# A change to a kernel

A Trainium2 kernel in Tile. Each change is traced through the code before it is run; then its result is given, and at the end why.

## The reference

~~~python
import numpy as np
def setup_inputs():
    B, N = 8, 2176
    return {
        "a": np.random.randn(B, N, N).astype(np.float32),
        "b": np.random.randn(B, N, N).astype(np.float32),
    }
def reference(a, b):
    prod = np.matmul(a, b)
    traces = np.diagonal(prod, axis1=1, axis2=2).sum(axis=-1)
    return traces.astype(np.float32)
import numpy as _np_drawn
_drawn = setup_inputs
def setup_inputs():
    _np_drawn.random.seed(228853995)
    return _drawn()
~~~

## The kernel

This version passes the check below.

~~~python
from contextlib import ExitStack
import concourse.bass as bass
import concourse.tile as tile
from concourse import mybir
from concourse._compat import with_exitstack
class Counted:
    def __init__(self, nc, name):
        self.sem, self.count = nc.alloc_semaphore(name), 0
    def by(self, ins, n=1):
        ins.then_inc(self.sem, n)
        self.count += n
        return self.count
@with_exitstack
def kernel_body(
    ctx: ExitStack,
    tc: tile.TileContext,
    a: bass.AP,
    b: bass.AP,
    out: bass.AP,
):
    nc = tc.nc
    P = 128
    BATCH, N, N2 = a.shape
    assert N == N2 and N % P == 0
    NT = N // P
    SIX, FIVE = 6, 5
    TWICE = 2 * SIX
    assert TWICE + FIVE == NT
    LAST = BATCH - 1
    bf16 = mybir.dt.bfloat16
    f32 = mybir.dt.float32
    MUL, ADD = mybir.AluOpType.mult, mybir.AluOpType.add
    SLOTS = 3
    HALF = 8 * P
    const = ctx.enter_context(tc.tile_pool(name="const", bufs=1))
    big = ctx.enter_context(tc.tile_pool(name="big", bufs=1))
    psum = ctx.enter_context(tc.tile_pool(name="psum", bufs=1, space=bass.MemoryType.PSUM))
    at = big.tile([P, NT, N], bf16, tag="at")
    a_six = big.tile([P, TWICE, N], bf16, tag="a_six")
    b_six = big.tile([P, TWICE, N], bf16, tag="b_six")
    five = big.tile([P, FIVE, N], bf16, tag="five")
    identity32 = const.tile([P, P], f32, tag="identity32")
    identity16 = const.tile([P, P], bf16, tag="identity16")
    ones = const.tile([P, 1], f32, tag="ones")
    sums = const.tile([P, 2 * LAST], f32, tag="sums")
    late = const.tile([P, 8], f32, tag="late")
    diagonal = const.tile([P, P], bf16, tag="diagonal")
    result = const.tile([P, BATCH], f32, tag="result")
    slots = [psum.tile([P, 8, P], f32, tag=f"aT{k}", name=f"aT{k}") for k in range(SLOTS)]
    trace_ps = psum.tile([P, P], f32, tag="trace")
    total = psum.tile([1, 2 * LAST + 1], f32, tag="total")
    groups = [(0, SIX), (SIX * P, SIX), (TWICE * P, FIVE)]
    def tiles_of(rows, start, m):
        words = rows.bitcast(f32)
        dst = at[:, :, start:start + P * m].rearrange("q v (p r) -> q v p r", r=m)
        pairs, singles = [], []
        for first, bm in groups:
            v = first // P
            if bm % 2 == 0:
                for t in range(bm // 2):
                    pairs.append((v + 2 * t, first // 2 + t, bm // 2))
            else:
                singles += [(v + r, first + r, bm) for r in range(bm)]
        for v, c0, step in pairs:
            yield (
                [(f32, r, words[:, r, c0:c0 + step * (P - 1) + 1:step]) for r in range(m)],
                dst[:, v:v + 2, :, :],
                lambda ps: ps[:, 0:m, :].bitcast(bf16).rearrange("q r (p s) -> q s p r", s=2),
            )
        each = 16 // m
        for at0 in range(0, len(singles), each):
            some = singles[at0:at0 + each]
            yield (
                [
                    (bf16, n * m + r, rows[:, r, c0:c0 + step * (P - 1) + 1:step])
                    for n, (_, c0, step) in enumerate(some) for r in range(m)
                ],
                dst[:, some[0][0]:some[0][0] + len(some), :, :],
                lambda ps, k=len(some): ps.bitcast(bf16).rearrange("q a b -> q (a b)")[
                    :, 0:k * m * P
                ].rearrange("q (n r p) -> q n p r", r=m, p=P),
            )
    six_tiles = [
        t for g in range(2)
        for t in tiles_of(a_six[:, g * SIX:(g + 1) * SIX, :], g * SIX * P, SIX)
    ]
    five_tiles = list(tiles_of(five, TWICE * P, FIVE))
    tiles = five_tiles + six_tiles
    EACH, HEAD = len(tiles), len(five_tiles)
    NECK = HEAD + len(six_tiles) // 2
    on_vector = [n for n in range(EACH) if n % 4 == 3]
    on_scalar = [n for n in range(EACH) if n % 4 != 3]
    def flat(t):
        return t.rearrange("p r k -> p (r k)")
    def six(src):
        return src[0:TWICE * P, :].rearrange("(g p r) k -> p g (r k)", g=2, r=SIX)
    def rows_of(src, start, m, r0, r1):
        return src[start:start + P * m, :].rearrange("(p r) k -> p (r k)", r=m)[:, r0 * N:r1 * N]
    by_twos = "p (g r) k -> p g (r k)"
    def last_b(v):
        if v < TWICE:
            return b_six[:, v, :]
        return five[:, v - TWICE, :]
    class Piece:
        def __init__(self, v0, v1, lo=0, hi=N):
            self.v0, self.v1, self.lo, self.hi = v0, v1, lo, hi
            t, base = (b_six, 0) if v0 < TWICE else (five, TWICE)
            start, m = next((s, m) for s, m in groups if s <= v0 * P < s + m * P)
            r0, r1 = v0 - start // P, v1 - start // P
            assert r1 <= m and (v1 - v0 == 1 or (lo, hi) == (0, N))
            self.dst = flat(t[:, v0 - base:v1 - base, :])[:, lo:hi + (v1 - v0 - 1) * N]
            src = b[LAST, start:start + P * m, :].rearrange("(p r) k -> p (r k)", r=m)
            self.src = src[:, r0 * N + lo:(r1 - 1) * N + hi]
    pieces = [
        Piece(TWICE, NT), Piece(0, 6), Piece(6, 8), Piece(8, 9), Piece(9, 10), Piece(10, 11),
        Piece(11, 12, 6 * P, N), Piece(11, 12, 2 * P, 6 * P), Piece(11, 12, 0, 2 * P),
    ]
    shares = [
        (0, FIVE * N, 0), (0, 3 * N, 7), (0, 0, 7), (0, 0, 6), (0, N, 6), (HALF, N, 2),
        (6 * P, 11 * P, 0), (0, 0, 0), (0, 0, 0),
    ]
    words = flat(b_six[:, 0:2, :].bitcast(f32))
    nc.scalar.dma_start(out=words, in_=rows_of(a[0], TWICE * P, FIVE, 0, 1))
    nc.scalar.copy(out=five[:, 0, :], in_=words)
    with tc.tile_critical(no_gpsimd_drain=True):
        def counted(name):
            return Counted(nc, name)
        unread = nc.alloc_semaphore("unread")
        d_a6, d_a5, d_b6, d_b5 = (counted(f"load_{x}") for x in ("a6", "a5", "b6", "b5"))
        d_a12 = counted("load_a12")
        d_late = [counted(f"late{n}") for n in range(len(pieces))]
        zeros, ready = counted("zeros"), counted("ready")
        moved, made = nc.alloc_semaphore("moved"), nc.alloc_semaphore("made")
        free = [nc.alloc_semaphore(f"free{k}") for k in range(SLOTS)]
        scalar_done, vector_done = counted("scalar_done"), counted("vector_done")
        product, early, added = counted("product"), counted("early"), counted("added")
        parts, summed, resulted = counted("parts"), counted("summed"), counted("resulted")
        stored, issued = counted("stored"), counted("issued")
        sp = nc.sync
        for n in range(BATCH):
            sp.wait_ge(d_a5.sem, 16 * (n + 1))
            sp.sem_inc(moved)
            sp.wait_ge(d_a6.sem, 16 * (n + 1))
            sp.sem_inc(moved)
            if n == LAST:
                sp.wait_ge(d_a12.sem, 16)
            sp.sem_inc(moved)
        gp = nc.gpsimd
        def fetch(count, dst, src):
            count.by(gp.dma_start(out=dst, in_=src), 16)
        for n in range(BATCH):
            if n == 0:
                fetch(d_a5, flat(five[:, 1:, :]), rows_of(a[0], TWICE * P, FIVE, 1, FIVE))
                fetch(d_a6, a_six.rearrange(by_twos, g=2), six(a[0]))
                tc.wait_critical_data_deps()
                gp.wait_ge(zeros.sem, 2)
                for t in (identity32, identity16):
                    ready.by(gp.affine_select(
                        out=t, in_=t, compare_op=mybir.AluOpType.not_equal, fill=1.0, base=0,
                        pattern=[[-1, P]], channel_multiplier=1,
                    ))
            else:
                gp.wait_ge(product.sem, 2 * n - 1)
                fetch(d_a5, flat(five), rows_of(a[n], TWICE * P, FIVE, 0, FIVE))
                gp.wait_ge(made, EACH * n)
                if n < LAST:
                    fetch(d_a6, a_six.rearrange(by_twos, g=2), six(a[n]))
                else:
                    for g, load in enumerate((d_a6, d_a12)):
                        fetch(
                            load, flat(a_six[:, g * SIX:(g + 1) * SIX, :]),
                            rows_of(a[n], g * SIX * P, SIX, 0, SIX),
                        )
            gp.wait_ge(made, EACH * n + HEAD)
            if n < LAST:
                fetch(d_b5, flat(five), rows_of(b[n], TWICE * P, FIVE, 0, FIVE))
                if n:
                    gp.wait_ge(product.sem, 2 * n)
                fetch(d_b6, b_six.rearrange(by_twos, g=2), six(b[n]))
                continue
            for k, piece in enumerate(pieces):
                if k == 1:
                    gp.wait_ge(product.sem, 2 * n)
                fetch(d_late[k], piece.dst, piece.src)
        for _ in range(20):
            gp.sem_inc(unread)
        gp.drain()
        pe = nc.tensor
        pe.wait_ge(ready.sem, 3)
        for k in range(SLOTS):
            pe.sem_inc(free[k])
        with pe.Fori(0, BATCH):
            for n, (moves, _, _) in enumerate(tiles):
                if n in (0, HEAD, NECK):
                    pe.wait_ge(moved, 1).then_inc(moved, -1)
                ps = slots[n % SLOTS]
                pe.wait_ge(free[n % SLOTS], 1).then_inc(free[n % SLOTS], -1)
                for dtype, place, src in moves:
                    if dtype == f32:
                        last = pe.transpose(ps[:, place, :], src, identity32)
                    else:
                        ps16 = ps.bitcast(bf16).rearrange("q a b -> q (a b)")
                        last = pe.transpose(ps16[:, place * P:(place + 1) * P], src, identity16)
                last.then_inc(made, 1)
        pe.wait_ge(product.sem, 2 * LAST)
        early.by(pe.matmul(total[:, 0:2 * LAST], ones, sums, start=True, stop=True))
        pe.wait_ge(scalar_done.sem, BATCH)
        pe.wait_ge(vector_done.sem, BATCH)
        work = []
        for k, (piece, (lo, hi, more)) in enumerate(zip(pieces, shares)):
            mine = []
            for v in range(piece.v0, piece.v1):
                row = last_b(v)
                for c in range(piece.lo, piece.hi, P):
                    if not lo <= (v - piece.v0) * N + c < hi:
                        mine.append((k, at[:, v, c:c + P], row[:, c:c + P]))
            work += mine
            if more:
                x = at[:, TWICE - 1, :]
                work += [(k, x[:, 0:P], x[:, 0:4 * P])] * more
        waited, real = -1, [w for w in work if w[2].shape[-1] == P]
        for w in work:
            k, x, y = w
            if k != waited:
                pe.wait_ge(d_late[k].sem, 16)
                waited = k
            if y.shape[-1] == P:
                ins = pe.matmul(trace_ps, x, y, start=w is real[0], stop=w is real[-1])
            else:
                pe.matmul(slots[0][:, 0:4, :], x, y, start=True, stop=True)
        added.by(ins)
        act = nc.scalar
        for n in range(BATCH):
            for t in on_scalar:
                _, dst, view = tiles[t]
                if t == on_scalar[0] and n:
                    act.wait_ge(product.sem, 2 * n)
                act.wait_ge(made, EACH * n + t + 1)
                ins = act.copy(out=dst, in_=view(slots[t % SLOTS]))
                if t != on_scalar[-1]:
                    ins.then_inc(free[t % SLOTS], 1)
                else:
                    scalar_done.by(ins)
        dve = nc.vector
        ready.by(dve.memset(ones, 1.0))
        for t in (identity32, identity16):
            zeros.by(dve.memset(t, 0.0))
        def multiply_reduce(x, y, acc, out=None):
            return dve.tensor_tensor_reduce(
                out=x if out is None else out, in0=x, in1=y, scale=1.0, scalar=0.0,
                op0=MUL, op1=ADD, accum_out=acc,
            )
        for n in range(BATCH):
            for t in on_vector:
                _, dst, view = tiles[t]
                if t == on_vector[0] and n:
                    dve.wait_ge(product.sem, 2 * n)
                dve.wait_ge(made, EACH * n + t + 1)
                ins = dve.tensor_copy(out=dst, in_=view(slots[t % SLOTS]))
                if t != on_vector[-1]:
                    ins.then_inc(free[t % SLOTS], 1)
                else:
                    vector_done.by(ins)
            dve.wait_ge(vector_done.sem, n + 1).then_inc(free[on_vector[-1] % SLOTS], 1)
            dve.wait_ge(scalar_done.sem, n + 1).then_inc(free[on_scalar[-1] % SLOTS], 1)
            if n == LAST:
                continue
            for k, (load, t, v0) in enumerate(((d_b5, five, TWICE), (d_b6, b_six, 0))):
                dve.wait_ge(load.sem, 16 * (n + 1))
                product.by(multiply_reduce(
                    flat(at[:, v0:v0 + t.shape[1], :]), flat(t), sums[:, 2 * n + k:2 * n + k + 1],
                ))
        dve.wait_ge(early.sem, 1)
        dve.reduce_sum(
            out=result[:1, 0:LAST],
            in_=total[:, 0:2 * LAST].rearrange("o (b n) -> o b n", n=2),
            axis=mybir.AxisListType.X,
        )
        cols = 0
        for k, (piece, (lo, hi, _)) in enumerate(zip(pieces, shares)):
            if hi > lo:
                dve.wait_ge(d_late[k].sem, 16)
                t, base = (b_six, 0) if piece.v0 < TWICE else (five, TWICE)
                x = flat(at[:, piece.v0:piece.v1, :])[:, lo:hi]
                y = flat(t[:, piece.v0 - base:piece.v1 - base, :])[:, lo:hi]
                parts.by(multiply_reduce(x, y, late[:, cols:cols + 1]))
                cols += 1
        dve.wait_ge(added.sem, 1)
        parts.by(multiply_reduce(identity32, trace_ps, late[:, cols:cols + 1], out=diagonal))
        cols += 1
        for c in range(cols):
            pe.wait_ge(parts.sem, c + 1)
            ins = pe.matmul(
                total[:, 2 * LAST:], ones, late[:, c:c + 1], start=c == 0, stop=c == cols - 1,
            )
        summed.by(ins)
        dve.wait_ge(summed.sem, 1)
        resulted.by(dve.tensor_copy(out=result[:1, LAST:], in_=total[:, 2 * LAST:]))
        sp.wait_ge(resulted.sem, 1)
        stored.by(sp.dma_start(
            out=out.rearrange("(a b) -> a b", a=1), in_=result[:1, :],
        ), 16)
        sp.wait_ge(stored.sem, 16)
_INS = ['a', 'b']
_OUTS = [((8,), 'float32')]
def kernel(**inputs):
    import numpy as _np
    import concourse.bacc as _bacc
    import concourse.tile as _tile
    from concourse import mybir as _mybir
    from concourse.bass_utils import run_bass_kernel_spmd as _run
    nc = _bacc.Bacc("TRN2", target_bir_lowering=False, num_devices=1)
    arrays, args = {}, []
    for name in _INS:
        a = _np.ascontiguousarray(inputs[name])
        if a.dtype.kind in "iu":
            a = a.astype(_np.int64)
        arrays[f"in_{name}_dram"] = a
        args.append(nc.dram_tensor(f"in_{name}_dram", a.shape, _mybir.dt.from_np(a.dtype), kind="ExternalInput").ap())
    for i, (shape, dtype) in enumerate(_OUTS):
        dt = _mybir.dt.from_np(_np.dtype(dtype))
        args.append(nc.dram_tensor(f"out_{i}_dram", shape, dt, kind="ExternalOutput").ap())
    with _tile.TileContext(nc) as tc:
        kernel_body(tc, *args)
    r = _run(nc, [arrays], core_ids=[0])
    got = tuple(r.results[0][f"out_{i}_dram"] for i in range(len(_OUTS)))
    return got[0]
~~~

## The check

Each version is built for the chip and then run in the instruction-level simulator with its race detector on. The run must end, and the outputs must be finite and agree with the reference within bounds. A version can fail by a data race, a semaphore race, a deadlock, NaN or inf, wrong values, a read of memory that it has not written, or a refusal by the build. The simulator fills memory that was never written with NaN and refuses most reads of bytes that still belong to an earlier tile. Tile gives a tile its slot at its first write; tiles of one tag take their slots in the order in which the code first writes them, while other ready work may be reordered; a deadlock over slots is found when the kernel is built.

## Change 1, to the kernel above

~~~diff
--- before.py
+++ after.py
@@ -300,7 +300,7 @@
         stored.by(sp.dma_start(
             out=out.rearrange("(a b) -> a b", a=1), in_=result[:1, :],
         ), 16)
-        sp.wait_ge(stored.sem, 16)
+    nc.gpsimd.wait_ge(stored.sem, nc.gpsimd.to_reg(16))
 _INS = ['a', 'b']
 _OUTS = [((8,), 'float32')]
 def kernel(**inputs):
~~~

### Trace

1. The diff has one hunk.
   - Removed: `sp.wait_ge(stored.sem, 16)`, the last SP instruction inside `tc.tile_critical(no_gpsimd_drain=True)`.
   - Added, at function indentation and so outside the critical section: `nc.gpsimd.wait_ge(stored.sem, nc.gpsimd.to_reg(16))`.
   - Touched: semaphore `stored`, one GpSimd register, the SP and GpSimd queues, and the store of `result[:1, :]` into `out`. No tile, tag, shape or PSUM bank changes, so no space sum is needed.

2. Increments of `stored`. The only one is `stored.by(sp.dma_start(out=out.rearrange(...), in_=result[:1, :]), 16)`. `counted("stored")` allocates the semaphore, and the value goes from 0 to 16 once. The Trainium skill, "DMA: Bandwidth & Descriptors", states that on a DMA issued from SP the sequencer writes 16 − k at once, each of the k engines adds 1 after its data, and only the full 16 means that all data landed. Could different increments meet the new wait? The threshold is 16 and one DMA supplies all 16, so only that completion meets it.

3. Is the name valid? `stored, issued = counted("stored"), counted("issued")` binds inside a `with` block of the same function, so `stored` remains in scope after the block. `nc.alloc_semaphore` is not a context manager here, and no printed line frees or clears the semaphore.

4. The removed wait. What did it guard? It followed the store on SP, and nothing came after it. No later instruction writes `result`, and none reads `out`. The store keeps its own guard, `sp.wait_ge(resulted.sem, 1)`, met by `dve.tensor_copy(out=result[:1, LAST:], ...)`. Columns 0:7 of `result` come from the earlier `dve.reduce_sum`; those lines and every wait around them are untouched. The removed wait had one job: holding the kernel open until the 32 bytes land.

5. Does the new wait do that job? GpSimd's stream ends with the nine `fetch(d_late[k], ...)` at n = 7, 20 times `gp.sem_inc(unread)`, and `gp.drain()`. The register load and the wait follow. GpSimd cannot pass until `stored` is 16, so the kernel cannot finish before the output is written, provided the wait stays in that stream ahead of the kernel's end.

6. Deadlock: does anything the store needs sit behind the new wait on GpSimd? The chain backwards is store, `resulted`, `summed`, `parts`, then `added`, `d_late[k]` and `early`.
   - Trip n = 0: GpSimd fetches `d_a5` and `d_a6`, gives `ready` two increments, then waits `made` ≥ HEAD.
   - Trip n = 3: waits `product` ≥ 5, `made` ≥ 3·EACH, `made` ≥ 3·EACH + HEAD, `product` ≥ 6.
   - Trip n = 7: waits `product` ≥ 13, then ≥ 14 at k = 1; `product` reaches 14 after seven trips of two increments.
   All these are unchanged and are traced before the new wait. Nothing GpSimd owes to the chain follows it.

7. Can the wait be hoisted ahead of the critical section? If it ran first, GpSimd would never fetch `a[0]` and the run would hang. The wait has no tile operand, so no data edge ties it to the section. The code traces it after the section, and a section is scheduled as one unit. The scheduler's placement of an instruction without tile operands is not in the printed lines. The printed order puts it last.

8. The section's exit. SP now leaves the section with its DMA in flight. Is the increment unordered with a clear? No printed line clears `stored`. If the exit code reset semaphores used inside the section, the late increments would race with that reset or the wait would hang. The exit code is not printed, and the Trainium skill does not say. On the printed lines the sequence is increment, then wait, with no clear.

9. Pool release. The `ExitStack` closes `const`, which holds `result`, after the function's last line. No tile is allocated afterwards, so nothing overwrites `result` while the DMA reads it.

10. The operand. `nc.gpsimd.to_reg(16)` puts the threshold in a register of the engine that waits. The value equals the former immediate, and it touches neither SBUF nor PSUM. The builder's rule on register thresholds outside a critical section is not printed.

11. Weighing. No fault follows from the printed lines. The possible ones, in the order met, are a refusal of the manual wait at build, a hoist of the wait into a hang, and a semaphore race at the section's exit; each depends on unprinted builder code. The riskiest access is the in-flight store reading `result` and writing `out` past the section's end, closed by `nc.gpsimd.wait_ge(stored.sem, nc.gpsimd.to_reg(16))`. The version is expected to pass with the same values.

Verdict before the run: it passes the check (chance of passing: 66 in 100).

### Result

The version deadlocked.

~~~text
DeadlockException: Deadlock detected!
simulate(): machine quiescent with 23 timeline(s) still parked — deadlock:
  core 0 I-1154: parked on SemWait { wait: SyncWait { sync_type: semaphore, id: 130, ant_name: Some("stored"), wait_mode: sem_ge_reg, wait_value: None, wait_reg: Some("Pool_val_16_1119") }, receive_overhead_ns: 8 }
  core 0 I-224: parked on SemWait { wait: SyncWait { sync_type: semaphore, id: 116, ant_name: Some("ready"), wait_mode: sem_ge_imm, wait_value: Some(3), wait_reg: None }, receive_overhead_ns: 12 }
  core 0 I-613: parked on SemWait { wait: SyncWait { sync_type: semaphore, id: 118, ant_name: Some("made"), wait_mode: sem_ge_imm, wait_value: Some(1), wait_reg: None }, receive_overhead_ns: 8 }
[cut]
~~~

## Trying a fix

Step 7 found this hoist. I-1154 parks on "stored" with "Pool_val_16_1119"; "ready" parks at 3 because the two `affine_select` increments likely sit behind it, and "made" at 1 follows. The message is cut. A repair must fix Pool's order: the wait belongs inside the section, after `gp.drain()`.

~~~diff
--- before.py
+++ after.py
@@ -301,5 +301,5 @@
             out=out.rearrange("(a b) -> a b", a=1), in_=result[:1, :],
         ), 16)
-    nc.gpsimd.wait_ge(stored.sem, nc.gpsimd.to_reg(16))
+        gp.wait_ge(stored.sem, gp.to_reg(16))
 _INS = ['a', 'b']
 _OUTS = [((8,), 'float32')]
~~~

Inside the critical section the wait keeps its place in GpSimd's stream, behind every fetch, both `affine_select` calls and `gp.drain()`, so nothing that the store needs stands behind it. The one store supplies all 16, and GpSimd still holds the end open. The remaining risks are how the build and the race detector treat a register threshold there, and an exit of the section that expects SP itself to have waited. Both look smaller than the fault removed. Chance of passing: 85 in 100.

The patched version passed the check.

The run confirms that the wait with a register threshold builds and passes inside the section, traced behind `gp.drain()`; the patched version was not run on a chip. It cures the fault: GpSimd now reaches the wait after all its work for the store. It gives up the wait's place outside `tc.tile_critical` and keeps the move from SP to GpSimd. That the `affine_select` pair sat behind the early wait was marked likely, but the failing message and the code settle it. PE was still parked on `ready` at 3, so `made` was still 0, and GpSimd could not have passed its `made` wait at n = 0 and reached the end of the section.

## Why change 1 failed

The check's rule decides: ready work may be reordered against the order of the code, and `nc.gpsimd.wait_ge(stored.sem, ...)` outside the section has its count in a register and no tile operand to tie it there. Before the change, `sp.wait_ge(stored.sem, 16)` stood inside `tc.tile_critical`, behind the store on SP's own queue.

A chip would hang too (not run): the Trainium skill, "PSUM — Partial Sum Buffer", states that GpSimd's queue is strictly first-in, first-out.

The trace in hindsight. Step 7 asked the right question, noted that "no data edge ties it to the section", and then closed on "The printed order puts it last." It took trace order for issue order for an instruction outside the section. The section uses what a ScalarE copy left in `five`, while the wait needs only a register. A section scheduled as one unit can still be overtaken from outside.

Step 5 ("The register load and the wait follow") and step 6 ("Nothing GpSimd owes to the chain follows it") rest on the same assumption and are false for the built order. So does step 8's "increment, then wait": GpSimd meets the early wait before the store can be issued. Step 11 is wrong to call the in-flight store the riskiest access, because that store is never issued. Its "No fault follows from the printed lines" is wrong too: the printed check lets ready work be reordered, and step 7 had found no data edge to hold back the wait, whose count is in a register. The counts in step 6 (5, 6, 13, 14) hold.

Of step 11's other two suspicions, a refusal at build is ruled out by the failing run itself, which reached the simulator. On the semaphore race at the section's exit: the failing version never issued the store, and the patched version waits for it inside the section.

To carry over. When a manual semaphore wait with its count in a register moves out of `tc.tile_critical`, look for the line that orders it after the section, because such a wait without tile operands can be scheduled earlier than it is written. If the waiting engine still owes the section work that leads to the increment, the early placement is a deadlock.
